# A change to a kernel

A Trainium2 kernel in raw Bass. Each change is traced through the code before it is run; then its result is given, and at the end why.

## The inputs

From the reference program:

~~~python
D_MODEL = 1024
BATCH = 1
SEQ = 512
DEPTH = 2
DEC_BATCH = 8
DEC_SEQ = 8
PAST_LEN = 1024
PAGE_SIZE = 128
N_A = DEPTH // 2
N_B = DEPTH - N_A
A_HEADS = 8
A_DK = 128
A_DV = 128
A_QK = A_HEADS * A_DK
A_VD = A_HEADS * A_DV
QKV_W = 2 * A_QK + A_VD
A_IN = QKV_W + A_VD + 2 * A_HEADS
A_CONV = 4
A_CHUNK = 64
B_HEADS = 8
B_DH = 64
B_VD = 2 * B_DH
B_QD = 2 * B_HEADS * B_DH
B_KVD = B_QD + B_HEADS * B_VD
ROPE_THETA = 10000.0
Q_BLOCK = 128
D_FF = 2816
F_CONV = 3
EPS = 1e-6
kernel_name = 'yoco_gdn_diffattn_convffn_step'
_drawn_inputs = setup_inputs
def setup_inputs(seed: int = 0) -> dict:
    key = jax.random.key(seed)
    ks = iter(jax.random.split(key, 40))
    f32 = jnp.float32
    def nrm(shape, scale):
        return jax.random.normal(next(ks), shape, f32) * scale
    def gain(shape):
        return 1.0 + nrm(shape, 0.02)
    n_pages = PAST_LEN // PAGE_SIZE
    n_used = DEC_BATCH * n_pages
    n_pool = n_used + max(n_used // 4, 1)
    page_table = jax.random.permutation(next(ks), n_pool)[:n_used].reshape(
        DEC_BATCH, n_pages).astype(jnp.int32)
    A = jax.random.uniform(next(ks), (N_A, A_HEADS), f32, 1.0, 16.0)
    dt = jnp.exp(jax.random.uniform(next(ks), (N_A, A_HEADS), f32, math.log(1e-3), math.log(1e-1)))
    return {
        'x_prompt': nrm((BATCH, SEQ, D_MODEL), 1.0),
        'x_sample': nrm((DEC_BATCH, DEC_SEQ, D_MODEL), 1.0),
        'state_delta': nrm((N_A, DEC_BATCH, A_HEADS, A_DK, A_DV), 0.1),
        'state_dconv': nrm((N_A, DEC_BATCH, A_CONV - 1, QKV_W), 1.0),
        'state_fconv': nrm((DEPTH, DEC_BATCH, F_CONV - 1, D_FF), 1.0),
        'cache_k': nrm((n_pool, PAGE_SIZE, 2 * B_HEADS, B_DH), 1.0),
        'cache_v': nrm((n_pool, PAGE_SIZE, B_HEADS, B_VD), 1.0),
        'page_table': page_table,
        'a_norm': gain((N_A, D_MODEL)),
        'a_w_in': nrm((N_A, D_MODEL, A_IN), D_MODEL ** -0.5),
        'a_conv_w': nrm((N_A, A_CONV, QKV_W), A_CONV ** -0.5),
        'a_A_log': jnp.log(A),
        'a_dt_bias': dt + jnp.log(-jnp.expm1(-dt)),
        'a_o_gain': gain((N_A, A_DV)),
        'a_w_out': nrm((N_A, A_VD, D_MODEL), A_VD ** -0.5),
        'kv_norm': gain((D_MODEL,)),
        'w_kv': nrm((D_MODEL, B_KVD), D_MODEL ** -0.5),
        'b_norm': gain((N_B, D_MODEL)),
        'b_w_q': nrm((N_B, D_MODEL, B_QD), D_MODEL ** -0.5),
        'b_lambda': nrm((N_B, 4, B_DH), 0.1),
        'b_subln': gain((N_B, B_VD)),
        'b_w_out': nrm((N_B, B_HEADS * B_VD, D_MODEL), (B_HEADS * B_VD) ** -0.5),
        'f_norm': gain((DEPTH, D_MODEL)),
        'f_w_up': nrm((DEPTH, D_MODEL, 2 * D_FF), D_MODEL ** -0.5),
        'f_conv_w': nrm((DEPTH, F_CONV, D_FF), F_CONV ** -0.5),
        'f_w_down': nrm((DEPTH, D_FF, D_MODEL), D_FF ** -0.5),
        'final_norm': gain((D_MODEL,)),
    }
def setup_inputs(seed=0):
    import zlib
    import numpy as np
    out = dict(_drawn_inputs(seed))
    spreads = {}
    factors = {'a_o_gain': 3.75, 'kv_norm': 2.85, 'b_norm': 5.566, 'b_subln': 6.295, 'final_norm': 2.79}
    for name, (base, spread) in spreads.items():
        noise = np.random.default_rng([zlib.crc32(name.encode()), seed]).standard_normal(out[name].shape)
        drawn = base * np.exp(spread * noise) if base else spread * noise
        out[name] = __import__('jax').numpy.asarray(drawn.astype(out[name].dtype))
    for name, factor in factors.items():
        out[name] = (out[name] * factor).astype(out[name].dtype)
    return out
~~~

## The kernel

This version passes the check below. Parts that the changes do not touch are left out, as marked.

~~~python
from contextlib import ExitStack
import concourse.bass as bass
from concourse import mybir
F32 = mybir.dt.float32
FR = mybir.dt.float32r
I32 = mybir.dt.int32
BF = mybir.dt.bfloat16
ALU = mybir.AluOpType
ACT = mybir.ActivationFunctionType
AX = mybir.AxisListType
P = 128
D = 1024
KB = D // P
SEQ = 512
NS = 8
TS = 8
ST = NS * TS
T = SEQ + ST
# ... lines 19 to 21 left out
H = 8
QKV = 3 * H * P
NQ = QKV // P
A_IN = QKV + H * P + 2 * H
CA = 4
# ... lines 27 to 37 left out
LA = SEQ + CA - 1 + NS * SA
LF = SEQ + CF - 1 + NS * SF
RA = NS * (CA - 1) + CA
# ... lines 41 to 46 left out
C_ID, C_ONE, C_PROMPT, C_SAMPLE = 0, 128, 256, 768
# ... lines 48 to 54 left out
C_END = 2706
O_BASE = 16512
O_HT = 0
O_ACC = O_HT + KB * T
O_SQ = O_ACC + T
O_RB = O_SQ + T
O_C = O_RB + T
# ... lines 62 to 64 left out
O_W = O_NT + 2 * KB * TD
O_R = O_W + 12288
END = 53144
def yoco_step(nc, io):
# ... lines 69 to 75 left out
    with ctx:
# ... lines 77 to 86 left out
        PS = ctx.enter_context(nc.psum_tensor("PS", [P, 8, 512], F32))
# ... lines 88 to 112 left out
        hT = at(O_HT, KB, T)
# ... lines 114 to 116 left out
        acc, sq, rb = at(O_ACC, T), at(O_SQ, T), at(O_RB, T)
        C = at(O_C, C_END)
# ... lines 119 to 121 left out
        def small(*shape):
# ... lines 123 to 129 left out
        gT = small(KB, 6)
        hgT = small(2)
        eps = small(1)
        one = small(1)
        tick = small(1)
        bst, gst = [small(4) for _ in range(2)], [small(4) for _ in range(2)]
        alog, dtb = small(H), small(H)
        beta, gate = small(NT + 1, H), small(NT + 1, H)
        sp1, sp2, sp3 = small(NT + 1, H), small(NT + 1, H), small(NT + 1, H)
        betaS, gateS = small(4), small(4)
        rt = small(NT + 1)
        lamv = at(O_R + 14000, 4, 64)
        lamt = at(O_R + 14256, 2, 64)
        lams = small(2)
        lame = small(2)
        nlam = small(1)
        rowc = small(1)
        gx16 = small(4, 16)
        egS = small(4, 16)
        taps = [small(RA) for _ in range(2)]
        NU = NT * H + 4
        scal = small(8, NU)
        gs_all = [small(8, 4) for _ in range(2)]
        gs = [(v[:, 0, :], v[:, 1:4, :].rearrange("p a b -> p (a b)"), v[:, 4, :], v[:, 5, :], v[:, 6, :], v[:, 7, :])
              for v in gs_all]
        tock = small(1)
        esum, nrm = small(3, NU), small(2 * NU)
        nmx, lsum, rl, cmix = small(4, 2), small(4, 2), small(4, 2), small(4)
        dnm, dl, drl = small(1), small(1), small(1)
        class Slots:
            def __init__(self, off, n, cols, raw=None):
                w = KB * cols
                self.n = n
                if raw is None:
                    raw = off
                else:
                    off -= n * w
                self.raw = [at(raw + i * w, KB, cols) for i in range(n)]
                self.raw2 = [at(raw + i * w, w) for i in range(n)]
# ... lines 169 to 173 left out
        inW = Slots(O_W, 2, P)
        oq = O_W + 6 * KB * P
        qkvT = at(oq, NQ, T)
        oz = oq + NQ * T
        zT = at(oz, H, T)
        o = oz + H * T
        X = at(oq, NT + 1, D)
        rowsG = at(oq + (NT + 1) * D, D)
        rowsH = at(oq + (NT + 2) * D, P)
# ... lines 183 to 189 stand in the diff
        cstA = at(o + 4 * LA, NQ, RA)
        tailA = at(o + 4 * LA + NQ * RA, NQ, TA)
        rowsA = at(o + 4 * LA + NQ * (RA + TA), QKV)
        gB = at(O_NT, 16, 512)
# ... lines 194 to 219 left out
        sel = at(o + KRING * D + 288, ST)
# ... lines 221 to 224 left out
        KTn = at(o, H, ST); o += H * ST
# ... lines 226 to 231 left out
        Pd = at(o, PAST + ST); o += PAST + ST
# ... lines 233 to 235 left out
        ident_b, causal_b, new_b = at_b(O_ACC, P), at_b(O_ACC + 64, P), at_b(O_ACC + 128, NS * ST)
        sqp, sqs = at(O_NT, H, SEQ), at(O_SQ, H, ST)
# ... lines 238 to 240 left out
        ld_c, ld_x, ld_g, ld_ra, ld_sm, ld_pt = (sem(n) for n in (
            "ld_c", "ld_x", "ld_g", "ld_ra", "ld_sm", "ld_pt"))
        ld_in = [sem(f"ld_in{n}") for n in range(2)]
# ... lines 244 to 254 left out
        ct_done, ct_evac = sem("ct_done"), sem("ct_evac")
        xt_done, h_ready = sem("xt_done"), sem("h_ready")
        acc_ready, nrm_mm, rb_ready, n_ready = sem("acc_ready"), sem("nrm_mm"), sem("rb_ready"), sem("n_ready")
        w_g, w_hi, w_lo = sem("w_g"), sem("w_hi"), sem("w_lo")
# ... lines 259 to 263 left out
        sq_ready, sq_used, ab_ev = sem("sq_ready"), sem("sq_used"), sem("ab_ev")
# ... lines 265 to 292 left out
        d_scores = PS.rearrange("p b n -> p (b n)")[:, 4 * 512:4 * 512 + PAST + ST]
# ... lines 294 to 296 left out
        W_IN, W_WO, W_UP, W_KV = 0, [32, 120], [40, 128], 108
# ... lines 298 to 304 left out
        def bc(v, n):
            return v.unsqueeze(2).to_broadcast([v.shape[0], v.shape[1], n])
        def bu(v, n):
            return v.unsqueeze(1).to_broadcast([v.shape[0], n, v.shape[1]])
# ... lines 309 to 341 left out
        block = ctx.enter_context(nc.Block())
        @block.sync
        def _(sp):
            for s, n in ((cm_evac, 2), (siluA, 2), (tailA_done, 2), (up_act, 2), (up_tail, 2), (act_lo, 2), (dn_ev, 4), (d_o, 1),
# ... lines 346 to 369 stand in the diff
            def stream(w, slots, sems, iters, done, base, started=False):
                if not started:
                    first_two(w, slots, sems)
                with sp.Fori(1, iters) as i:
# ... lines 374 to 380 stand in the diff
            sp.wait_ge(gdv[1], NT * len(R_DVE))
            sp.wait_ge(gac[1], NT * len(R_ACT))
            sp.wait_ge(gpl[1], NT * len(R_POOL))
            for u in range(4):
# ... lines 385 to 390 left out
            first_two(w_out, woutA.raw, ld_wo)
# ... lines 392 to 396 left out
            stream(w_out, woutA.raw, ld_wo, 4, w_lo, W_WO[0], True)
            sp.wait_ge(s_out, 16 * 9)
            def ffn(l):
# ... lines 400 to 403 left out
                for j in range(2):
                    for v in range(2):
                        sp.dma_start(upW.raw[2 * j + v], w[:, :, v * FF + j * P:v * FF + (j + 1) * P]
# ... lines 407 to 412 left out
                for p in range(3):
                    b0, nb = FB[p], NB[p]
                    with sp.Fori(0 if p else 1, nb // 2) as i:
                        for j in range(2):
                            for v in range(2):
                                sp.wait_ge(w_lo, 4 * i + (W_UP[l] + TB[p] + 2 * j + v - 3))
                                sp.dma_start(upW.raw[2 * j + v],
                                             w[:, :, bass.ds(v * FF + (b0 + j) * P + 2 * P * i, P)]
                                             ).then_inc(ld_up[2 * j + v], 16)
                    with sp.Fori(0, 2) as i:
                        for m in range(4):
                            sp.wait_ge(w_lo, 4 * i + (W_UP[l] + TB[p] + 2 * nb + m - 3))
                            sp.dma_start(upW.raw[m][:, 0:nb, :], w_down[:, b0:b0 + nb, bass.ds(4 * P * i + m * P, P)]
                                         ).then_inc(ld_up[m], 16)
                if l == 0:
                    for n in range(2):
                        sp.wait_ge(w_lo, W_UP[0] + FT - 2 + 2 * n)
                        sp.dma_start(kvW.raw[n], kvq[n]).then_inc(ld_kv[n], 16)
# ... lines 431 to 436 left out
            def out_kv(n):
                c = n % 2
                for t in range(NT + 1):
                    rows = P if t < NT else ST
                    m = 5 * c + t
                    if n < 2:
                        sp.wait_ge(rope_done, m + 1)
                        src, s = tok[m % 2][0:rows, :], out_k[m % 2]
                        kd, sd = p_k, s_k
                    else:
                        sp.wait_ge(v_done, m + 1)
                        src, s = (Vp[:, t, c * 512:(c + 1) * 512] if t < NT else Vn[0:ST, c * 512:(c + 1) * 512]), out_s
# ... lines 449 to 452 left out
            for n in range(2, 12):
                sp.wait_ge(w_lo, W_KV + n - 1)
                sp.dma_start(kvW.raw[n % 2], kvq[n]).then_inc(ld_kv[n % 2], 16)
                if n % 2 and 3 <= n < 11:
                    out_kv((n - 3) // 2)
            sp.wait_ge(kv_mm, 30)
            sp.wait_ge(kt_tr, 20)
# ... lines 460 to 466 stand in the diff
                    sp.wait_ge(free, count)
                sp.dma_start(slot, cache[bass.ds(idx, 1)].rearrange("a p h d -> p (a h d)")).then_inc(landed, 16)
            def k_page(s, j, dyn):
                page(cache_k, Kr[:, j % KRING], ld_kp[j], bass.ds(NPG * s + j, 1) if dyn else slice(NPG * s + j, NPG * s + j + 1),
# ... lines 471 to 491 left out
            stream(b_w_out[0].rearrange("(k p) n -> p k n", p=P), woutB.raw, ld_wo, 4, w_lo, W_WO[1])
            ffn(1)
            for t in range(NT + 1):
                sp.wait_ge(yt_evac, t + 1)
                rows = P if t < NT else ST
                dst = y_prompt[0, t * P:(t + 1) * P, :] if t < NT else y_sample.rearrange("s t d -> (s t) d")
                sp.dma_start(dst, ytok[t % 2][0:rows, :]).then_inc(out_y[t % 2], 16)
# ... lines 499 to 505 left out
        def _(pe):
            def mm(out, lhsT, rhs, start=True, stop=True):
                return nc.tensor.matmul(out, lhsT, rhs, start=start, stop=stop)
            def tr(out, in_, n=P):
                return nc.tensor.transpose(out, in_, ident[0:n, 0:n])
            pe.wait_ge(ld_c, 16)
            pe.wait_ge(ld_g, 16 * 8)
# ... lines 513 to 522 stand in the diff
                    pe.wait_ge(h_ready, m - 1)
                b = 3 + 2 * (m % 2)
# ... lines 525 to 530 stand in the diff
                return mm(out, wl, h, False, stop)
            def norm(n, bank, whole=True, tokens=None):
                pe.wait_ge(acc_ready, n + 1)
                for h in range(2 if whole else 0):
                    last = mm(PS[:, bank + h, 0:HALF], ones, acc[:, h * HALF:(h + 1) * HALF])
                if tokens is not None:
                    for t in range(NT):
                        mm(PS[:, tokens, t:t + 1], acc[:, t * P:(t + 1) * P], ones[:, 0:1])
                    mm(PS[0:ST, tokens, NT:NT + 1], acc[:, SEQ:T], ones[:, 0:1])
                    last = mm(PS[ST:P, tokens, NT:NT + 1], acc[:, SEQ:T], ones[:, 0:1])
                last.then_inc(nrm_mm, 1)
            def channels3(n2, w, wbase, h, l, base, heads=False, first=0, sums=False):
                with pe.Fori(first, n2) as i:
                    for n in range(2):
                        pe.wait_ge(w_lo, 2 * i + (wbase + n + 1))
# ... lines 546 to 558 left out
            def norm_sums(i, n):
                pe.wait_ge(sq_ready, 2 * i + (KB + n + 1))
                for t in range(NT):
                    mm(PS[:, 4, bass.ds(2 * i + (16 * t + n), 1)] if not isinstance(i, int) else
                       PS[:, 4, 16 * t + 2 * i + n:16 * t + 2 * i + n + 1], sqn[n][:, t * P:(t + 1) * P], ones[:, 0:1])
                mm(PS[:, 6, one_of(i)],
                   sqh[n], ones[:, 0:1], n == 0, n == 1
                   ).then_inc(sq_used, 1)
            def up(l, p):
                with pe.Fori(0, NB[p] // 2) as i:
                    for j in range(2):
# ... lines 570 to 572 left out
                        for v in range(2):
# ... lines 574 to 576 left out
                            pe.wait_ge(w_lo, 4 * i + (W_UP[l] + TB[p] + n + 1))
# ... lines 578 to 585 left out
            def down(l, p):
# ... lines 587 to 594 left out
                with pe.Fori(0, 2) as i:
                    for n in range(4):
# ... lines 597 to 603 left out
                        pe.wait_ge(w_lo, 4 * i + (W_UP[l] + TB[p] + 2 * nb + n + 1))
# ... lines 605 to 612 left out
            pe.wait_ge(h_ready, KB)
            pe.wait_ge(ct_evac, 2)
            pe.wait_ge(ab_x, 1)
            for h in range(2):
                for k in range(KB):
                    last = mm(PS[0:16, h, 0:HALF], wabg[:, k, :], hT[:, k, h * HALF:(h + 1) * HALF],
                              k == 0, k == KB - 1)
            last.then_inc(ab_mm, 1)
            norm(0, 4, True, 6)
            pe.wait_ge(ab_ev, 1)
            for t in range(NT + 1):
# ... lines 624 to 629 stand in the diff
            for n in range(2):
                norm_sums(H - 1, n)
            pe.wait_ge(gates, 1)
            for c, tri, end in ((0, C_PROMPT, ones), (NT * H, C_SAMPLE, C[:, C_SAME:C_SAME + P])):
                v = gateS if c else gate[:, 0:NT, :].rearrange("p a h -> p (a h)")
                n = 4 if c else NT * H
                mm(PS[:, 5, c:c + n], C[:, tri:tri + P], v)
                last = mm(PS[:, 5, NU + c:NU + c + n], end, v)
            last.then_inc(ab_mm, 1)
            channels3(16, inW, W_IN, xh, xl, B_IN, first=H + 1)
# ... lines 640 to 642 left out
            for b in range(NQ):
                last = tr(PS[0:TA, b // 4, (b % 4) * P:(b % 4 + 1) * P], tailA[:, b, :])
            last.then_inc(tr_done, 1)
            pe.wait_ge(tr_evac, 1)
            def delta(groups, it, sample):
                cp = C_SAMPLE if sample else C_PROMPT
# ... lines 649 to 652 left out
                for r, g in turns(groups):
# ... lines 654 to 665 left out
                    if r == 1:
                        mm(PS[:, b[1], :], ones, G[:, GX, :])
                        for u in range(4):
                            tr(bk(2, u), sl(KS, u))
                        for u in range(4):
                            last = tr(bk(3, u), sl(VS, u))
                    elif r == 2:
                        for u in range(4):
                            last = tr(bk(0, u), sl(KH, u))
# ... lines 675 to 679 left out
                    elif r == 4:
                        for u in range(4):
                            tr(bk(0, u), sl(AM_, u))
                        for u in range(4):
                            last = tr(bk(1, u), sl(EE, u))
# ... lines 685 to 786 left out
            def ffn(l):
# ... lines 788 to 791 left out
                last.then_inc(ct_done, 1)
                norm(1 + 2 * l, 4)
                pe.wait_ge(ct_evac, 3 + l)
# ... lines 795 to 807 left out
            def kv_turn(r):
                rows = P if r % 5 < NT else ST
# ... lines 810 to 815 left out
            for n in range(6):
                for h in range(2):
                    pe.wait_ge(w_lo, W_KV + 2 * n + h + 1)
# ... lines 819 to 891 left out
            def d_turn_probs(s):
# ... lines 893 to 895 left out
                tr(PS[0:ST, 6, P:2 * P], Pd[:, PAST:PAST + ST]).then_inc(d_pt, 1)
# ... lines 897 to 960 left out
            for t in range(NT + 1):
                rows = P if t < NT else ST
                if t >= 2:
                    pe.wait_ge(yt_evac, t - 1)
                for k in range(KB):
                    last = tr(PS[0:rows, 2 + 2 * (t % 2) + k // 4, (k % 4) * P:(k % 4 + 1) * P],
                              nT[:, k, t * P:t * P + rows])
                last.then_inc(yt_done, 1)
        @block.vector
        def _(dve):
# ... lines 971 to 973 left out
            def copy(out, in_):
                return V.tensor_copy(out, in_)
# ... lines 976 to 980 left out
            V.memset(one, 1.0).then_inc(eps_set, 1)
            V.memset(padA[0][:, 0:CA - 1], 0.0).then_inc(convA, 1)
            V.memset(padA[1][:, 0:CA - 1], 0.0).then_inc(convA, 1)
            dve.wait_ge(ct_done, 1)
# ... lines 985 to 992 stand in the diff
                    tt(xl[:, k, 0:T], hT[:, k, :], xh_f[:, k, 0:T], ALU.subtract).then_inc(xl_ready, 1)
                else:
                    V.scalar_tensor_tensor(xl[:, k, 0:T], hT[:, k, :], gT[:, k, n:n + 1], xh_f[:, k, 0:T],
                                           ALU.mult, ALU.subtract).then_inc(xl_ready, 1)
# ... lines 997 to 1019 stand in the diff
            link(tt(beta, ab[:, :, 0:H], bc(rt, H), ALU.mult))
            link(tt(sp1, ab[:, :, H:2 * H], bc(rt, H), ALU.mult))
            link(tt(sp1, sp1, bu(dtb, NT + 1), ALU.add))
            V.scalar_tensor_tensor(sp2, sp1, -1.0, sp1, ALU.mult, ALU.max).then_inc(ab_x, 1)
            dve.wait_ge(ab_exp, 1)
            link(V.tensor_scalar(beta, beta, 1.0, None, ALU.add))
            link(V.reciprocal(beta, beta))
            link(V.tensor_scalar(sp1, sp1, 0.0, None, ALU.max))
            link(tt(sp1, sp1, sp2, ALU.add))
            link(V.scalar_tensor_tensor(gate, sp1, -1.0, bu(alog, NT + 1), ALU.mult, ALU.mult))
# ... lines 1030 to 1040 left out
            V.tensor_reduce(lams, lamt, AX.X, ALU.add).then_inc(lam_v, 1)
            dve.wait_ge(lam_e, 1)
            link(V.scalar_tensor_tensor(nlam, lame[:, 1:2], -LAM_INIT, lame[:, 0:1], ALU.add, ALU.subtract))
            V.scalar_tensor_tensor(rowc, C[:, C_MAP + 1:C_MAP + 2], nlam, C[:, C_MAP:C_MAP + 1], ALU.mult,
                                   ALU.add).then_inc(lam_ok, 1)
            def pads(pad, b, taps_):
                r = SEQ - HALF
                tt(pad[:, taps_:taps_ + HALF], PS[:, b, 0:HALF], rb[:, 0:HALF], ALU.mult)
                tt(pad[:, taps_ + HALF:taps_ + SEQ], PS[:, b + 1, 0:r], rb[:, HALF:SEQ], ALU.mult)
                return tt(pad[:, SEQ + taps_:SEQ + taps_ + NS * (taps_ + TS)].rearrange(
                    "p (s x) -> p s x", s=NS)[:, :, taps_:taps_ + TS],
                    PS[:, b + 1, r:HALF].rearrange("p (s x) -> p s x", s=NS),
                    rb[:, SEQ:T].rearrange("p (s x) -> p s x", s=NS), ALU.mult)
            with dve.Fori(0, NQ // 2) as i:
                ch.enter(10 * i)
                for n in range(2):
                    pad, cv, tp = padA[n], cvA[n], taps[n]
                    link(copy(tp, cstA[:, bass.ds(2 * i + n, 1), :].rearrange("p a b -> p (a b)")))
# ... lines 1059 to 1061 left out
                    pads(padA[n], 2 * n, CA - 1).then_inc(cm_evac, 1)
                    w = NS * (CA - 1)
                    link(copy(pad[:, SEQ + CA - 1:LA].rearrange("p (s x) -> p s x", s=NS)[:, :, 0:CA - 1],
# ... lines 1065 to 1067 left out
                    m = LA - CA + 1
                    link(V.tensor_scalar(cv[:, 0:m], pad[:, 0:m], tp[:, w:w + 1], None, ALU.mult))
                    for a in range(1, CA):
                        ins = V.scalar_tensor_tensor(cv[:, 0:m], pad[:, a:a + m], tp[:, w + a:w + a + 1],
                                                     cv[:, 0:m], ALU.mult, ALU.add)
                        if a < CA - 1:
# ... lines 1074 to 1082 left out
            with dve.Fori(0, 4) as i:
                for n in range(2):
                    dve.wait_ge(cm_done, NQ + 2 * i + (n + 1))
                    tt(two(zT[:, bass.ds(2 * i + n, 1), :].rearrange("p a b -> p (a b)")), halves(2 * n),
                       two(rb), ALU.mult).then_inc(cm_evac, 1)
# ... lines 1088 to 1192 left out
            def z_low(m):
                dve.wait_ge(xh_ready, X_Z + m + 1)
                tt(zl[:, m, :], zT[:, m, :], zh_f[:, m, :], ALU.subtract).then_inc(xl_ready, 1)
            def state(u):
                dve.wait_ge(s_upd_mm, u + 1)
                v = SS[:, u].rearrange("p (c a) n -> p c (a n)", c=4)
                tt(v, v, PS[:, 4:8, :], ALU.add).then_inc(s_upd, 1)
# ... lines 1200 to 1202 left out
            for m in range(H):
                dve.wait_ge(hn_rb, m + 1)
                tt(zT[:, m, :], zT[:, m, :], osq[:, m, :], ALU.mult).then_inc(hn_out, 1)
# ... lines 1206 to 1214 left out
            def residual(base, xbase=None, n=None, done=None):
                for m in range(KB):
# ... lines 1217 to 1222 left out
                    tt(two(hT[:, m, :]), halves(banks), two(hT[:, m, :]), ALU.add).then_inc(cm_evac, 1)
# ... lines 1224 to 1268 left out
            def ffn(l):
# ... lines 1270 to 1273 left out
                dve.wait_ge(ct_done, 3 + l)
                copy(cstF.rearrange("p a b -> p (a b)"), PS[:, 6, 0:NF * RF]).then_inc(ct_evac, 1)
                dve.wait_ge(ct_evac, 3 + l)
                dve.wait_ge(rb_ready, 2 + 2 * l)
                for p in range(3):
                    gated(l, p, w, m)
                    base = FT * l + TB[p] + 2 * NB[p]
                    if p < 2:
                        for c in range(KB):
                            dve.wait_ge(ft_done, base + c + 1)
                            tt(two(hT[:, c, :]), halves(2 * (c % 4)), two(hT[:, c, :]), ALU.add).then_inc(dn_ev, 1)
# ... lines 1285 to 1296 left out
            def rope(r, m, t, c):
                rows = P if t < NT else ST
# ... lines 1299 to 1315 left out
                tt(tok[r % 2][0:rows, :], ra[0:rows, :], rbb[0:rows, :], ALU.add).then_inc(rope_done, 1)
# ... lines 1317 to 1327 left out
            def p_mix(p, qt):
# ... lines 1329 to 1334 left out
                V.scalar_tensor_tensor(Am[qt % 2][:, 0:n], Pm[qt % 2][:, 1, 0:n], cmix[:, qt:qt + 1],
                                       Am[qt % 2][:, 0:n], ALU.mult, ALU.add).then_inc(pam, 1)
# ... lines 1337 to 1357 left out
            def d_out(s):
                dve.wait_ge(d_sel, s + 1)
                copy(OT[:, :, SEQ + TS * s:SEQ + TS * (s + 1)], PS[:, 6, ST:2 * ST].rearrange("p (q t) -> p q t", q=H)).then_inc(d_o, 1)
# ... lines 1361 to 1383 left out
            rows = ident.rearrange("p (j r m t) -> p j r m t", j=4, r=2, m=2)
# ... lines 1385 to 1415 left out
            for t in range(NT + 1):
                rows = P if t < NT else ST
# ... lines 1418 to 1420 left out
                copy(two(ytok[t % 2][0:rows, :]), PS[0:rows, 2 + 2 * (t % 2):4 + 2 * (t % 2), :]).then_inc(yt_evac, 1)
        @block.scalar
        def _(act):
# ... lines 1424 to 1426 left out
            def f(out, in_, func, **kw):
                return A.activation(out, in_, func, **kw)
            def copy(out, in_):
                return A.activation(out, in_, ACT.Copy)
            def norm(n, bank, whole=True, tokens=None):
# ... lines 1432 to 1436 left out
                if whole:
                    link(f(two(rb), halves(bank), ACT.Ln, bias=eps, scale=1.0 / D))
# ... lines 1439 to 1442 left out
                if whole:
                    ins = f(rb, rb, ACT.Exp, scale=-0.5)
                ins.then_inc(rb_ready, 1)
            def high(k, n):
                if n is None:
                    copy(xh[:, k, 0:T], hT[:, k, :]).then_inc(xh_ready, 1)
                else:
                    A.activation(xh[:, k, 0:T], hT[:, k, :], ACT.Copy, scale=gT[:, k, n:n + 1]).then_inc(xh_ready, 1)
            def double(base):
                act.wait_ge(xh_ready, base + 8)
# ... lines 1453 to 1474 stand in the diff
            f(sp2, sp2, ACT.Ln, bias=one).then_inc(ab_exp, 1)
            act.wait_ge(lam_v, 1)
            f(lame, lams, ACT.Exp).then_inc(lam_e, 1)
            def silu_block(i, n):
                act.wait_ge(cm_done, 2 * i + (n + 1))
                act.wait_ge(ld_in[n], 16 * i + 32)
                weights(inW, n)
# ... lines 1482 to 1484 left out
                f(blk[:, SEQ:T].rearrange("p (s x) -> p s x", s=NS),
                  cvA[n][:, SEQ + CA - 1:LA].rearrange("p (s x) -> p s x", s=NS)[:, :, 0:TS],
                  ACT.Silu).then_inc(siluA, 1)
                return blk
            with act.Fori(0, H) as i:
                for n in range(2):
                    blk = silu_block(i, n)
                    act.wait_ge(siluA, 2 * i + (n + 3))
                    act.wait_ge(sq_used, 2 * i + (KB + n - 1))
                    copy(tock, eps)
                    f(sqn[n][:, 0:SEQ], blk[:, 0:SEQ], ACT.Square)
                    f(sqh[n][:, n * ST:(n + 1) * ST], blk[:, SEQ:T], ACT.Square).then_inc(sq_ready, 1)
            with act.Fori(H, NQ // 2) as i:
                for n in range(2):
                    silu_block(i, n)
            for m in range(H):
# ... lines 1501 to 1507 left out
                if m < H - 2:
                    act.wait_ge(cm_done, NQ + m + 1)
                    act.wait_ge(ld_in[m % 2], 16 * (NQ // 2 + 1 + m // 2 + 1))
                    weights(inW, m % 2)
                act.wait_ge(cm_evac, NQ + m + 3)
                f(zT[:, m, :], zT[:, m, :], ACT.Silu).then_inc(z_act, 1)
            def delta(groups, it, sample):
# ... lines 1515 to 1526 left out
                for r, g in turns(groups):
                    if r not in R_ACT:
                        continue
# ... lines 1530 to 1575 left out
            for m in range(H):
                f(osq[:, m, :], osq[:, m, :], ACT.Square).then_inc(hn_sq, 1)
# ... lines 1578 to 1583 left out
            for m in range(H):
                act.wait_ge(hn_out, m + 1)
                copy(zh[:, m, :], zT[:, m, :]).then_inc(xh_ready, 1)
# ... lines 1587 to 1626 left out
            def turned(r):
# ... lines 1628 to 1634 left out
                elif r < 10:
                    copy(KTn[:, 4 * c:4 * c + 4, :], src[:, :, 0:ST]).then_inc(kt_ev, 1)
                else:
                    f(QT[:, 4 * c:4 * c + 4, SEQ:T], src[:, :, 0:ST], ACT.Copy, scale=0.125).then_inc(kt_ev, 1)
# ... lines 1639 to 1647 left out
            for n in range(6):
# ... lines 1649 to 1653 left out
                if n in (2, 3):
                    for t in range(NT + 1):
                        rows = P if t < NT else ST
                        act.wait_ge(kv_mm, 5 * n + t + 1)
                        c = slice((n - 2) * 512, (n - 1) * 512)
                        dst = Vp[:, t, c] if t < NT else Vn[0:ST, c]
                        A.activation(dst, PS[0:rows, t, :], ACT.Copy, scale=rt[0:rows, t:t + 1]).then_inc(v_done, 1)
# ... lines 1661 to 1692 left out
            def d_pe_copy(s):
                act.wait_ge(d_pt, s + 1)
                copy(PTd[:, 4:8, :].rearrange("p a b -> p (a b)"), PS[:, 5, :])
                copy(PTd[0:ST, 8, :], PS[0:ST, 6, P:2 * P]).then_inc(d_pe, 1)
            def pair(p, s):
# ... lines 1698 to 1705 left out
                for qt in range(1, NT):
                    if not first and qt == 1:
                        d_pe_copy(s)
                    k_even(p, 2 * qt)
                    p_exp(p, qt)
                    p_turned(p, qt - 1)
                    k_even(p, 2 * qt + 1)
                    if not first and qt < 3:
# ... lines 1714 to 1720 stand in the diff
            d_exp(NS - 1)
            d_pe_copy(NS - 1)
            for m in range(H):
                act.wait_ge(hn_mm, H + m + 1)
# ... lines 1725 to 1746 left out
        def _(pool):
            G_ = nc.gpsimd
            ch = Chain(pool, pool_ch)
            link = ch.link
            def copy(out, in_):
                return G_.tensor_copy(out, in_)
            def mul(out, a, b):
                return G_.tensor_tensor(out, a, b, ALU.mult)
            def take_wait():
                link(mul(tick, eps, eps))
            def squares(n, loop, ready, base):
                pool.wait_ge(ready, base + 1)
                link(G_.memset(acc, 0.0))
                if not loop:
                    for m in range(KB):
                        pool.wait_ge(ready, base + m + 1)
                        link(mul(sq, hT[:, m, :], hT[:, m, :]))
                        link(G_.tensor_tensor(acc, acc, sq, ALU.add))
                else:
                    with pool.Fori(0, KB) as m:
# ... lines 1767 to 1769 left out
                        v = hT[:, bass.ds(m, 1), :].rearrange("p a b -> p (a b)")
                        link(mul(sq, v, v))
                        link(G_.tensor_tensor(acc, acc, sq, ALU.add))
                        ch.leave(3, KB)
                pool.sem_inc(acc_ready, 1)
            def low(w, n, idx):
                pool.wait_ge(w_hi, idx + 1)
                G_.tensor_tensor(w.lo2[n], w.raw2[n], w.hi_f[n], ALU.subtract).then_inc(w_lo, 1)
            def out_product(l, w):
                for m in range(KB):
                    if m < KB - 2:
                        low(w, m % 2, W_WO[l] + m + 2)
                    pool.wait_ge(cm_evac, B_WO[l] + m + 3)
                    if m == 0:
                        link(G_.memset(acc, 0.0))
                    link(mul(sq, hT[:, m, :], hT[:, m, :]))
# ... lines 1786 to 1797 stand in the diff
                ch.enter(2 * i)
                for n in range(2):
                    pool.wait_ge(w_hi, 2 * i + (n + 3))
                    G_.tensor_tensor(inW.lo2[n], inW.raw2[n], inW.hi_f[n], ALU.subtract).then_inc(w_lo, 1)
# ... lines 1802 to 1804 left out
                    copy(dst[:, 0:CA - 1], padA[n][:, SEQ:SEQ + CA - 1])
                    copy(dst[:, CA - 1:TA].rearrange("p (s x) -> p s x", s=NS),
                         padA[n][:, SEQ + CA - 1:LA].rearrange("p (s x) -> p s x", s=NS)[:, :, TS:SA]
                         ).then_inc(tailA_done, 1)
                ch.leave(2, NQ // 2)
            for m in range(H - 2):
                low(inW, m % 2, NQ + m + 2)
            def delta(groups, it, sample):
                cp = C_SAMPLE if sample else C_PROMPT
                M = [C[:, cp + P * n:cp + P * (n + 1)] for n in range(4)]
# ... lines 1815 to 1831 left out
                for r in R_POOL:
                    for g in groups:
# ... lines 1834 to 1847 left out
                        elif r == 14:
                            pool.wait_ge(gdv[g], len(R_DVE) * it + upto(R_DVE, 14))
                            Sg = S[:, 4 * g:4 * g + 4, :]
                            if sample:
                                pool.sem_inc(gpl[g], 1)
                                continue
# ... lines 1854 to 1882 left out
            def ffn(l):
# ... lines 1884 to 1886 left out
                def refill(i, n, t):
                    pool.wait_ge(w_hi, 4 * i + (W_UP[l] + t + n + 5))
                    G_.tensor_tensor(upW.lo2[n], upW.raw2[n], upW.hi_f[n], ALU.subtract).then_inc(w_lo, 1)
                for p in range(3):
                    with pool.Fori(0, NB[p] // 2) as i:
                        ch.enter(2 * i)
                        for n in range(2):
# ... lines 1894 to 1905 left out
                            mul(v, v, rb[:, SEQ:T].rearrange("p (s x) -> p s x", s=NS)).then_inc(up_scl, 1)
# ... lines 1907 to 1919 left out
            copy(causal_b, C[:, C_CAUSAL:C_CAUSAL + P]).then_inc(b_masks, 1)
            copy(new_b, C[:, C_NEW:C_NEW + NS * ST]).then_inc(b_masks, 1)
# ... lines 1922 to 1942 left out
            for m in range(1, H, 2):
                pool.wait_ge(o_hi, m + 1)
                G_.tensor_tensor(ol[:, m, 0:SEQ], OT[:, m, 0:SEQ], oh_f[:, m, 0:SEQ], ALU.subtract).then_inc(o_loP, 1)
# ... lines 1946 to 2001 left out
~~~

## The check

Each version is built for the chip and then run in the instruction-level simulator with its race detector on. The run must end, and the outputs must be finite and agree with the reference within bounds. A version can fail by a data race, a semaphore race, a deadlock, NaN or inf, wrong values, a read of memory that it has not written, or a refusal by the build. The simulator fills memory that was never written with NaN and refuses most reads of bytes that still belong to an earlier tile.

## Change 1, to the kernel above

~~~diff
--- before.py
+++ after.py
@@ -183,7 +183,7 @@
         rowsI = at(oq + 6400, QKV)
         wab, wabg = at(oq + 9600, KB, 16), at(oq + 9728, KB, 16)
         abT = at(oq + 6400, TD)
-        sqb, sqn = [sq, rb], [sq, acc]
+        sqb, sqn = [zT[:, k, :] for k in range(KB)], [sq, acc]
         sqh = [at(O_S + n * P, P) for n in range(2)]
         padA = [at(o + n * LA, LA) for n in range(2)]
         cvA = [at(o + 2 * LA + n * LA, LA) for n in range(2)]
@@ -346,24 +346,18 @@
                          (o_out[0], 1), (o_out[1], 1), (psc, 4), (pex, 4), (pam, 4), (pat, 4), (pae, 4), (ppv, 4), (poe, 4)):
                 sp.sem_inc(s, n)
             with nc.allow_non_contiguous_dma(reason="small rows"):
-                sp.dma_start(C, consts).then_inc(ld_c, 16)
+                sp.dma_start(C[:, 0:C_PROMPT], consts[:, 0:C_PROMPT]).then_inc(ld_c, 16)
                 sp.dma_start(X[:, 0:NT, :], x_prompt[0].rearrange("(t p) d -> p t d", p=P)).then_inc(ld_x, 16)
                 sp.dma_start(X[0:ST, NT, :], x_sample.rearrange("s t d -> (s t) d")).then_inc(ld_x, 16)
-                for r, v in enumerate((a_norm[0:1], f_norm[0:1], kv_norm.unsqueeze(0), b_norm[0:1], f_norm[1:2],
-                                       final_norm.unsqueeze(0))):
-                    sp.dma_start(rowsG[r:r + 1, :], v).then_inc(ld_g, 16)
-                sp.dma_start(rowsH[0:1, :], a_o_gain[0:1]).then_inc(ld_g, 16)
-                sp.dma_start(rowsH[1:2, :], b_subln[0:1]).then_inc(ld_g, 16)
-                n = NS * (CA - 1)
-                sp.dma_start(rowsI[0:n, :], state_dconv[0].rearrange("s r c -> (s r) c")).then_inc(ld_ra, 16)
-                sp.dma_start(rowsI[n:RA, :], a_conv_w[0]).then_inc(ld_ra, 16)
-                sp.dma_start(alog, a_A_log[0:1].to_broadcast([P, H])).then_inc(ld_sm, 16)
-                sp.dma_start(dtb, a_dt_bias[0:1].to_broadcast([P, H])).then_inc(ld_sm, 16)
+                w_in = a_w_in[0].rearrange("(k p) n -> p k n", p=P)
+                for n in range(2):
+                    sp.dma_start(inW.raw[n], w_in[:, :, n * P:(n + 1) * P]).then_inc(ld_in[n], 16)
+                sp.dma_start(C[:, C_PROMPT:C_END], consts[:, C_PROMPT:C_END]).then_inc(ld_pt, 16)
+                sp.dma_start(alog, a_A_log[0:1].to_broadcast([P, H])).then_inc(ld_pt, 16)
+                sp.dma_start(dtb, a_dt_bias[0:1].to_broadcast([P, H])).then_inc(ld_pt, 16)
                 sp.dma_start(lamv.rearrange("p a b -> p (a b)"),
-                             b_lambda.rearrange("n a b -> n (a b)").to_broadcast([P, 256])).then_inc(ld_sm, 16)
+                             b_lambda.rearrange("n a b -> n (a b)").to_broadcast([P, 256])).then_inc(ld_pt, 16)
                 sp.dma_start(pages[:, :], page_table.rearrange("(a s) n -> a (s n)", a=1)).then_inc(ld_pt, 16)
-                w_in = a_w_in[0].rearrange("(k p) n -> p k n", p=P)
-                sp.dma_start(wab, w_in[:, :, A_IN - 2 * H:A_IN]).then_inc(ld_sm, 16)
             def first_two(w, slots, sems):
                 for n in range(2):
                     sp.dma_start(slots[n], w[:, :, n * P:(n + 1) * P]).then_inc(sems[n], 16)
@@ -374,7 +368,7 @@
                     for n in range(2):
                         sp.wait_ge(done, base + 2 * i + (n - 1))
                         sp.dma_start(slots[n], w[:, :, bass.ds(2 * P * i + n * P, P)]).then_inc(sems[n], 16)
-            stream(w_in, inW.raw, ld_in, 16, w_lo, W_IN)
+            stream(w_in, inW.raw, ld_in, 16, w_lo, W_IN, True)
             sp.wait_ge(tr_evac, 1)
             sp.dma_start(p_dconv[0, 0], rowsA[0:CA - 1, :]).then_inc(out_rows, 16)
             sp.dma_start(s_dconv[0].rearrange("s r c -> (s r) c"), rowsA[CA - 1:TA, :]).then_inc(out_rows, 16)
@@ -460,7 +454,7 @@
             sp.wait_ge(out_k[0], 16 * 5)
             sp.wait_ge(out_k[1], 16 * 5)
             sp.wait_ge(out_rows, 16 * 4)
-            sp.wait_ge(ld_pt, 16)
+            sp.wait_ge(ld_pt, 16 * 5)
             def page(cache, slot, landed, n, free=None, count=None):
                 idx = sp.value_load(pages[0:1, n], min_val=0, max_val=cache_k.shape[0] - 1)
                 if free is not None:
@@ -513,10 +507,6 @@
             for m in range(KB):
                 tr(PS[:, 0, 6 * m:6 * m + 6], rowsG[0:6, m * P:(m + 1) * P], 6)
             tr(PS[:, 0, 48:50], rowsH[0:2, 0:P], 2).then_inc(ct_done, 1)
-            pe.wait_ge(ld_ra, 32)
-            for b in range(NQ):
-                last = tr(PS[:, 1 + b // 12, RA * (b % 12):RA * (b % 12 + 1)], rowsI[0:RA, b * P:(b + 1) * P], RA)
-            last.then_inc(ct_done, 1)
             pe.wait_ge(ld_x, 32)
             for m in range(KB):
                 if m >= 2:
@@ -525,6 +515,13 @@
                 for t in range(NT):
                     tr(PS[:, b, t * P:(t + 1) * P], X[:, t, m * P:(m + 1) * P])
                 tr(PS[:, b + 1, 0:ST], X[0:ST, NT, m * P:(m + 1) * P], ST).then_inc(xt_done, 1)
+                if m < 2:
+                    continue
+                if m == 2:
+                    pe.wait_ge(ld_ra, 32)
+                for c in range(4 * (m - 2), 4 * (m - 1)):
+                    last = tr(PS[:, 1 + c // 12, RA * (c % 12):RA * (c % 12 + 1)], rowsI[0:RA, c * P:(c + 1) * P], RA)
+            last.then_inc(ct_done, 1)
             def mm3(out, wh, wl, h, l, start, stop):
                 mm(out, wh, h, start, False)
                 mm(out, wh, l, False, False)
@@ -624,6 +621,7 @@
                 last = tr(PS[:, 7, 16 * t:16 * t + 16], abT[0:16, t * P:(t + 1) * P], 16)
             last.then_inc(ab_mm, 1)
             pe.wait_ge(xl_ready, X_A + 8)
+            pe.wait_ge(ld_pt, 16 * 5)
             channels3(1, inW, W_IN, xh, xl, B_IN)
             channels3(H, inW, W_IN, xh, xl, B_IN, first=1, sums=True)
             channels3(H + 1, inW, W_IN, xh, xl, B_IN, first=H)
@@ -985,8 +983,6 @@
             copy(gT.rearrange("p a b -> p (a b)"), PS[:, 0, 0:48]).then_inc(ct_evac, 1)
             link(copy(hgT, PS[:, 0, 48:50]))
             link(V.tensor_scalar(hgT[:, 1:2], hgT[:, 1:2], 1.0 - LAM_INIT, None, ALU.mult))
-            dve.wait_ge(ct_done, 2)
-            copy(cstA[:, :, :].rearrange("p (a b) c -> p a (b c)", a=2), PS[:, 1:3, 0:12 * RA]).then_inc(ct_evac, 1)
             def low(k, base, n):
                 dve.wait_ge(xh_ready, base + k + 1)
                 if n is None:
@@ -997,23 +993,24 @@
             def double(base):
                 dve.wait_ge(xl_ready, base + 8)
                 copy(xl[:, :, T:TD], xl_f[:, :, SEQ:T]).then_inc(dup, 1)
-            dve.wait_ge(ld_sm, 16 * 4)
-            dve.wait_ge(ct_evac, 2)
+            dve.wait_ge(ld_sm, 16)
+            dve.wait_ge(ct_evac, 1)
             tt(wabg, wab, bc(gT[:, :, 0], 16), ALU.mult).then_inc(ab_x, 1)
             for m in range(KB):
                 b = 3 + 2 * (m % 2)
                 dve.wait_ge(xt_done, m + 1)
-                copy(hT[:, m, 0:SEQ], PS[:, b, 0:SEQ])
-                copy(hT[:, m, SEQ:T], PS[:, b + 1, 0:ST]).then_inc(h_ready, 1)
+                copy(hT[:, m, :], PS[:, b:b + 2, :].rearrange("p a n -> p (a n)")[:, 0:T]).then_inc(h_ready, 1)
                 if m:
                     low(m - 1, X_A, 0)
             low(KB - 1, X_A, 0)
+            dve.wait_ge(ct_done, 2)
+            copy(cstA[:, :, :].rearrange("p (a b) c -> p a (b c)", a=2), PS[:, 1:3, 0:12 * RA]).then_inc(ct_evac, 1)
             def norm(n, dst, wait_rb):
                 dve.wait_ge(rb_ready, wait_rb)
                 for k in range(KB):
                     V.scalar_tensor_tensor(dst[:, k, 0:T], hT[:, k, :], gT[:, k, n:n + 1], rb, ALU.mult,
                                            ALU.mult).then_inc(n_ready, 1)
-            dve.wait_ge(ld_sm, 16 * 4)
+            dve.wait_ge(ld_pt, 16 * 5)
             dve.wait_ge(ab_mm, 2)
             ab = PS[:, 7, 0:16 * (NT + 1)].rearrange("p (t c) -> p t c", c=16)
             dve.wait_ge(rb_ready, 1)
@@ -1453,22 +1450,30 @@
                 copy(xh[:, :, T:TD], xh_f[:, :, SEQ:T]).then_inc(dup, 1)
             def weights(w, n):
                 copy(w.hi2[n], w.raw2[n]).then_inc(w_hi, 1)
-            for n in range(2):
-                act.wait_ge(ld_in[n], 16)
-                weights(inW, n)
+            with nc.allow_non_contiguous_dma(reason="small rows"):
+                for r, v in enumerate((a_norm[0:1], f_norm[0:1], kv_norm.unsqueeze(0), b_norm[0:1], f_norm[1:2],
+                                       final_norm.unsqueeze(0))):
+                    act.dma_start(rowsG[r:r + 1, :], v).then_inc(ld_g, 16)
+                act.dma_start(rowsH[0:1, :], a_o_gain[0:1]).then_inc(ld_g, 16)
+                act.dma_start(rowsH[1:2, :], b_subln[0:1]).then_inc(ld_g, 16)
+                act.dma_start(wab, a_w_in[0].rearrange("(k p) n -> p k n", p=P)[:, :, A_IN - 2 * H:A_IN]).then_inc(ld_sm, 16)
+                n = NS * (CA - 1)
+                act.dma_start(rowsI[0:n, :], state_dconv[0].rearrange("s r c -> (s r) c")).then_inc(ld_ra, 16)
+                act.dma_start(rowsI[n:RA, :], a_conv_w[0]).then_inc(ld_ra, 16)
             act.wait_ge(ct_evac, 1)
             for k in range(KB):
+                if k in (2, 3):
+                    act.wait_ge(ld_in[k - 2], 16)
+                    weights(inW, k - 2)
                 act.wait_ge(h_ready, k + 1)
                 high(k, 0)
-                if k >= 2:
-                    act.wait_ge(sq_used, k - 1)
-                f(sqb[k % 2], hT[:, k, :], ACT.Square).then_inc(sq_ready, 1)
+                f(sqb[k], hT[:, k, :], ACT.Square).then_inc(sq_ready, 1)
             act.wait_ge(ab_mm, 1)
             copy(two(abT[0:16, 0:T]), PS[0:16, 0:2, 0:HALF])
             copy(abT[0:16, T:TD], PS[0:16, 1, HALF - ST:HALF]).then_inc(ab_ev, 1)
             norm(0, 4, True, 6)
             act.wait_ge(ab_x, 2)
-            act.wait_ge(ld_sm, 16 * 4)
+            act.wait_ge(ld_pt, 16 * 5)
             link(f(beta, beta, ACT.Exp, scale=-1.0))
             link(f(sp2, sp2, ACT.Exp, scale=-1.0))
             link(f(alog, alog, ACT.Exp))
@@ -1714,7 +1719,7 @@
                         for j in range(4 * qt - 4, 4 * qt):
                             v_page(p, j)
                 p_turned(p, NT - 1)
-            act.wait_ge(ld_pt, 16)
+            act.wait_ge(ld_pt, 16 * 5)
             pair(0, None)
             for p in range(1, H):
                 pair(p, p - 1)
@@ -1786,12 +1791,12 @@
                     link(G_.tensor_tensor(acc, acc, sq, ALU.add))
                 pool.sem_inc(acc_ready, 1)
             pool.wait_ge(eps_set, 1)
-            for n in range(2):
-                low(inW, n, W_IN + n)
             link(G_.memset(acc, 0.0))
             for m in range(KB):
+                if m in (2, 3):
+                    low(inW, m - 2, W_IN + m - 2)
                 pool.wait_ge(sq_ready, m + 1)
-                G_.tensor_tensor(acc, acc, sqb[m % 2], ALU.add).then_inc(sq_used, 1)
+                G_.tensor_tensor(acc, acc, sqb[m], ALU.add).then_inc(sq_used, 1)
                 pool.wait_ge(sq_used, m + 1)
             pool.sem_inc(acc_ready, 1)
             with pool.Fori(0, NQ // 2) as i:
~~~

### Trace

1. Hunks in diff order.
 - `sqb` becomes the eight blocks `zT[:, k, :]`; `sqn` stays `[sq, acc]`.
 - SP start: constants split at column 256. The head goes on `ld_c`. The tail, `alog`, `dtb`, `lamv` and `pages` go on `ld_pt`. The first two `inW.raw` loads move up. The gain rows, `rowsI` and `wab` leave SP.
 - `stream(..., True)` for w_in; SP's `ld_pt` wait becomes 80.
 - PE: the `rowsI` transposes (banks 1, 2) move into the m loop of X transposes (banks 3 to 6). A new `ld_pt` wait precedes `channels3`.
 - DVE: the `cstA` copy moves after the h loop, two h copies merge into one, and waits on `ld_sm`, `ct_evac` and `ld_pt` change.
 - ACT: issues 11 DMAs; `weights` moves to k = 2, 3; `sq_used` waits are dropped; `ld_pt` becomes 80.
 - Pool: `low` moves to m = 2, 3 and reads `sqb[m]`.

2. Do the new square buffers collide with anything live? With T = 576, `oz = oq + NQ * T` is oq + 13824, and zT ends at oq + 18432. Early tenants from oq are X to 5120, rowsG to 6144, rowsH to 6272, `rowsI` 6400 to 9472, `wab` 9600 to 9728 and `wabg` to 9856. All end below 13824. `padA` starts at oq + 18432, right after zT. `inW` uses 6 * 1024 words below oq. The bytes are free.

3. Who orders later writes to zT? Pool reads block m, then waits `sq_used >= m + 1`, and after the eighth it increments `acc_ready`. PE `norm(0)` waits for that; later DVE writes zT behind `cm_done >= NQ + 1`, which comes from PE products after the norm. Each block is written once in the start phase, so ACT needs no reuse wait. Pool's read of block 7 follows `sq_ready >= 8`.

4. Can the remaining `sq_used` waits now be met wrongly? ACT's first is for 0 + 8 + 0 - 1 = 7, then 8 at n = 1. PE's own increments need `sq_ready >= 9`, which ACT emits only after `norm(0, 4, True, 6)`. The body of ACT's norm is partly hidden. PE produces those sums only behind `acc_ready`, and by the `gates` chain PE has passed the norm before `channels3`. Pool's eight are therefore complete before PE's ninth. The count is unambiguous, and the write of `sqn[1] = acc` follows PE's reading of acc.

5. DMA counts. `ld_g`: six gain rows and two rowsH rows, 128, which matches PE's `16 * 8`. `ld_ra`: 2 * 16 = 32. `ld_sm`: only `wab`, 16, and DVE waits 16. `ld_pt`: C tail, alog, dtb, lamv, pages = 80, and every printed wait says `16 * 5`. With all five waited in full, no partial count is trusted. `ld_in[n]` receives 16 from the moved loads, and `started=True` stops a second issue. The loop starts at i = 1, with waits `w_lo >= 1` and 2 before it overwrites raw 0 and 1.

6. Does anyone read the constants' tail before it lands? PE's early work uses `ident` and `ones`, at offsets 0 and 128 by `C_ID, C_ONE`; both end by 256 = `C_PROMPT`, inside the head. The first tail reads on PE are `C[:, tri:tri + P]`, after its new `ld_pt` wait. DVE reads `C_MAP` after its own wait for 80. `alog`, `dtb` and `lamv` are used on DVE and ACT after 80. Pool's `M` reads come in `delta`, behind work of engines that waited; some of those lines are left out. Pool's wait on `gates`, which DVE raises after its own wait for 80, carries the order.

7. PE interleaving. m = 0, 1: X transposes, `continue`. m = 2: `h_ready >= 1`, transposes to banks 3 and 4, `ld_ra >= 32`, then c = 0..3 into bank 1. m = 5: c = 12..15, bank 2. m = 7: c = 20..23, bank 2, columns to 12 * 28 = 336. All 24 blocks are covered, and `last` is c = 23, carrying `ct_done` to 2. DVE meanwhile reads bank 0 or the other pair of 3..6, never 1 or 2 before `ct_done >= 2`. No bank is shared across engines in flight.

8. Could the new order deadlock? PE at m needs `h_ready >= m - 1`. DVE's copy m needs `xt_done >= m + 1`, and `low(m - 1)` needs `xh_ready >= m`, which ACT gives at k = m - 1 after `h_ready >= m`. ACT at k = 2 needs `ld_in[0]`, which SP issues unconditionally. DVE first needs `ld_sm` and `ct_evac >= 1`; the first comes from ACT's DMA list, issued before ACT waits on `ct_evac`. Pool at m = 2 needs `w_hi >= 1`, which ACT emits at k = 2 with no need of Pool. At the tail DVE waits `ct_done >= 2` while PE, having finished its loop, waits `ct_evac >= 2`; DVE then supplies it. Everything proceeds.

9. The merged copy: `PS[:, b:b + 2, :]` flattened, `[:, 0:T]`, is 512 columns of bank b and 64 of bank b + 1, exactly the written ones. For b = 5 it touches banks 5 and 6. The Trainium skill, "Advanced Engine Details and Errata", lets one instruction read several PSUM banks; dtype is fp32 and there is one PSUM input. `h_ready` rides on this copy, so it covers both banks before PE reuses them.

10. Lost same-engine waits. DVE formerly waited `ct_evac >= 2` after writing `cstA`; now only 1. The conv loop later reads `cstA` on DVE, and the VectorE page warns that such a read needs a semaphore. DVE waits `ab_mm >= 2`, and PE reached `ab_mm` only after `pe.wait_ge(ct_evac, 2)`. The read is ordered through PE. `wabg` reads gT after `ct_evac >= 1`, whose increment sits on the gT copy. `low` rereads hT after `xh_ready`, which follows `h_ready`.

11. `abT` lies over `rowsI` (oq + 6400). ACT writes it after `ab_mm >= 1`; PE's `rowsI` transposes precede that matmul, and matmuls complete in program order. The products into banks 0 and 1 wait for `ct_evac >= 2`, after the gT, hgT and `cstA` reads. `norm(0, 4)` and bank 6 follow `h_ready >= 8`.

12. New issue engine: plain fp32 copies from ACT are HWDGE, allowed, with no cast. Destinations are first written there. `w_in` is bound on SP before `stream`; ACT writes out its own expression. The moved Pool `low` touches only inW and leaves the `acc` chain waiting on `sq_used`.

13. Weighing: no fault is found in any hunk. The riskiest access is DVE's later read of `cstA` without its direct wait, closed by `pe.wait_ge(ct_evac, 2)` ahead of `ab_mm`. Remaining doubt lies in left-out lines that may read the constants' tail on `ld_c` alone. The forecast is a pass.

Verdict before the run: it passes the check (chance of passing: 87 in 100).

### Result

The version passed the check. It also gave the right result on a Trainium2 chip.

## Why change 1 passed

A near version failed with a semaphore race:

~~~text
SemaphoreRace: SP (I-223) increments semaphore 100:ld_c from 16 to 32 and is not ordered after PE (I-1504)'s wait for it >= 16, which can be met by SP (I-218) (incremented it to 16) and also by this update: on hardware the wait may pass after either.
~~~

From that version to this one (the hunks that bear on the fault; 2 others are left out):

~~~diff
--- before.py
+++ after.py
@@ -353,5 +353,5 @@
                 for n in range(2):
                     sp.dma_start(inW.raw[n], w_in[:, :, n * P:(n + 1) * P]).then_inc(ld_in[n], 16)
-                sp.dma_start(C[:, C_PROMPT:C_END], consts[:, C_PROMPT:C_END]).then_inc(ld_c, 16)
+                sp.dma_start(C[:, C_PROMPT:C_END], consts[:, C_PROMPT:C_END]).then_inc(ld_pt, 16)
                 sp.dma_start(alog, a_A_log[0:1].to_broadcast([P, H])).then_inc(ld_pt, 16)
                 sp.dma_start(dtb, a_dt_bias[0:1].to_broadcast([P, H])).then_inc(ld_pt, 16)
@@ -455,5 +455,5 @@
             sp.wait_ge(out_k[1], 16 * 5)
             sp.wait_ge(out_rows, 16 * 4)
-            sp.wait_ge(ld_pt, 16 * 4)
+            sp.wait_ge(ld_pt, 16 * 5)
             def page(cache, slot, landed, n, free=None, count=None):
                 idx = sp.value_load(pages[0:1, n], min_val=0, max_val=cache_k.shape[0] - 1)
@@ -622,5 +622,5 @@
             last.then_inc(ab_mm, 1)
             pe.wait_ge(xl_ready, X_A + 8)
-            pe.wait_ge(ld_c, 32)
+            pe.wait_ge(ld_pt, 16 * 5)
             channels3(1, inW, W_IN, xh, xl, B_IN)
             channels3(H, inW, W_IN, xh, xl, B_IN, first=1, sums=True)
@@ -1011,6 +1011,5 @@
                     V.scalar_tensor_tensor(dst[:, k, 0:T], hT[:, k, :], gT[:, k, n:n + 1], rb, ALU.mult,
                                            ALU.mult).then_inc(n_ready, 1)
-            dve.wait_ge(ld_pt, 16 * 4)
-            dve.wait_ge(ld_c, 32)
+            dve.wait_ge(ld_pt, 16 * 5)
             dve.wait_ge(ab_mm, 2)
             ab = PS[:, 7, 0:16 * (NT + 1)].rearrange("p (t c) -> p t c", c=16)
@@ -1475,5 +1474,5 @@
             norm(0, 4, True, 6)
             act.wait_ge(ab_x, 2)
-            act.wait_ge(ld_pt, 16 * 4)
+            act.wait_ge(ld_pt, 16 * 5)
             link(f(beta, beta, ACT.Exp, scale=-1.0))
             link(f(sp2, sp2, ACT.Exp, scale=-1.0))
@@ -1721,5 +1720,5 @@
                             v_page(p, j)
                 p_turned(p, NT - 1)
-            act.wait_ge(ld_pt, 16 * 4)
+            act.wait_ge(ld_pt, 16 * 5)
             pair(0, None)
             for p in range(1, H):
~~~

Change 1 splits one load of the constants in two. The easiest break is PE's `pe.wait_ge(ld_c, 16)`, which guards the first transposes with `ident`, in columns 0 to 127.

In this version only `sp.dma_start(C[:, 0:C_PROMPT], ...)` raises `ld_c` in the printed code, so 16 can only mean that the head landed. The tail counts on `ld_pt` with `alog`, `dtb`, `lamv` and `pages`: 5 * 16 = 80. Every printed wait on `ld_pt` asks for `16 * 5`, the full sum.

The near version put `.then_inc(ld_c, 16)` on the tail too. SP issues it with no wait on PE or on the head's landing, so I-223's step from 16 to 32 is ordered neither after PE's wait I-1504 for 16 nor after the head's increment, which that wait counted. The message says that the wait may pass after either update. Those are the only two printed increments of `ld_c`, the head issued first, so I-218 is the head load and I-223 the tail load. The deciding rule is the message's. The Trainium skill's DMA page gives the ground: two DMAs in flight on one semaphore can fill its count together, and completion is not FIFO per issuing engine. PE could then transpose with an identity not fully landed; that was not run on a chip.

The squares hold as well: each k has its own `sqb[k]`, written once, so ACT needs no reuse wait.

The trace in hindsight. The forecast was right. Step 5 decided it: all five `ld_pt` loads are waited for in full, 80, so no partial count is trusted. It checked `ld_pt` but never said that `ld_c` still has only one increment, where the near version broke.

Step 4 is false in "by the `gates` chain PE has passed the norm before `channels3`": `pe.wait_ge(gates, 1)` stands after `norm_sums(H - 1, n)`. The order comes from PE's program, where `norm(0, 4, True, 6)` precedes `channels3`.

Step 4 (ACT's norm) and step 6 (Pool's reads in `delta`) rested partly on left-out lines. The pass settles for the simulator step 13's doubt about left-out readers of the constants' tail.

To carry over. When one load is split into several DMAs, check that a wait for the first part's count cannot be met by a later part: order the later part's increment after that wait or after the first part's increment, or give the later part another semaphore and recount every wait on the semaphore that takes it to the full sum.
